# A change to a kernel

A Trainium2 kernel in raw Bass for eight cores. Each change is traced through the code before it is run; then its result is given, and at the end why.

## The inputs

From the reference program:

~~~python
D_MODEL = 1024
BATCH = 1
SEQ = 512
DEPTH = 2
GRID_W = 64
CTX_LEN = 256
N_MIXERS = 4
MIX_CONV = 0
MIX_POOL = 1
MIX_MLA = 2
MIX_CHUNK = 3
BRANCH = D_MODEL
EPS = 1e-6
CONV_WIDTH = 31
POOL_WINDOWS = (2, 4, 8, 16)
POOL_GROUP = BRANCH // len(POOL_WINDOWS)
MLA_HEADS = D_MODEL // 128
MLA_NOPE = 128
MLA_ROPE = 64
MLA_V = 128
MLA_Q_RANK = 3 * D_MODEL // 8
MLA_KV_RANK = D_MODEL // 4
MLA_KVC = MLA_KV_RANK + MLA_ROPE
MLA_SCALE = (MLA_NOPE + MLA_ROPE) ** -0.5
ROPE_THETA = 10000.0
Q_BLOCK = 128
CHUNK = 128
CHUNK_GROUPS = 8
CHUNK_GC = BRANCH // CHUNK_GROUPS
DEPTH_2 = 1
SB_HEADS = 16
SB_HEAD_DIM = 64
SB_WIDTH = SB_HEADS * SB_HEAD_DIM
RET_HEADS = 4
RET_QK_DIM = 256
RET_V_DIM = 2 * RET_QK_DIM
RET_QK_WIDTH = RET_HEADS * RET_QK_DIM
RET_V_WIDTH = RET_HEADS * RET_V_DIM
N_BRANCH = 2
BLOCK = 128
D_FF = -(-8 * D_MODEL // (3 * 256)) * 256
ROPE_BASE = 10000.0
N_MOD = 6
IN_WIDTH = 3 * SB_WIDTH + 2 * RET_QK_WIDTH + 2 * RET_V_WIDTH + N_BRANCH * D_MODEL
def setup_inputs(seed=0):
    out = dict(first_inputs(seed))
    for name, value in second_inputs(seed + 1).items():
        if name != "x":
            out[name + "_2"] = value
    return out
def setup_inputs(seed=0):
    import zlib
    import numpy as np
    out = dict(_drawn_inputs(seed))
    spreads = {}
    factors = {'norm_g': 3.2,
     'b_mod': 5.792,
     'cv_db': 8.0,
     'cv_ln_g': 7.122,
     'cv_ln_b': 8.0,
     'pl_scale': 5.311,
     'g_norm1_2': 13.561,
     'b_branch_2': 62.926,
     'g_norm2_2': 13.07,
     'g_final_2': 8.145}
    for name, (base, spread) in spreads.items():
        noise = np.random.default_rng([zlib.crc32(name.encode()), seed]).standard_normal(out[name].shape)
        drawn = base * np.exp(spread * noise) if base else spread * noise
        out[name] = jnp.asarray(drawn.astype(out[name].dtype))
    for name, factor in factors.items():
        out[name] = (out[name] * factor).astype(out[name].dtype)
    return out
~~~

## The kernel

This version passes the check below. Parts that the changes do not touch are left out, as marked.

~~~python
from contextlib import ExitStack
import numpy as np
import concourse.bass as bass
from concourse import mybir
P = 128
N_CORES = 8
D = 1024
T = 512
OWN = T // N_CORES
KB = D // P
TB = T // P
TILE_W = 256
# ... lines 13 to 25 left out
GROUPS = 4
# ... lines 27 to 35 left out
N_SB = N_POOL_OUT + 4
WIDE = ("sk", "sv", "rk")
STEPS = ("own_h", "late", "late_sum", "late_turn", "pick_h", "split", "scores", "after", "attend", "gain2", "rope", "gates", "ret_scores", "turn_h", "mix_h", "drain", "head_squares",
         "head_norm", "norm2", "final")
def plan():
    items = [("pick_h",), ("sk", 0), ("own_h",), ("sv", 0), ("late_sum", 3), ("sq", 0), ("late_turn", 8), ("split", 2), ("sq", 1), ("br", 0), ("scores", 0), ("late", 2)]
    fill = [("br", 1), ("br", 2), ("br", 3), ("rg", 0), ("rg", 1), ("rg", 2)]
    for g in range(GROUPS - 1):
        items += [("split", 2 * g + 3), ("late", 2), ("sk", g + 1), ("late", 2), ("after", g), fill[2 * g], ("attend", g)]
        items += [("split", 2 * g + 4), ("late", 2), ("sv", g + 1), fill[2 * g + 1], ("late_sum", 4 + g), ("scores", g + 1), ("late_turn", 9 + g)]
        items += [("late", 2)] if g < 2 else []
    items += [("rope",), ("gain2",), ("split", 9), ("rk", 0), ("after", 3), ("rq", 0), ("attend", 3), ("gates", "br")]
    items += [("split", 10), ("rk", 1), ("psb", 0), ("rq", 1), ("rg", 3), ("ret_scores", 0), ("split", 11), ("rk", 2), ("psb", 1)]
    items += [("rk", 3), ("ret_scores", 1), ("ret_scores", 2), ("turn_h", 0), ("ret_scores", 3)] + [("turn_h", q) for q in range(1, 4)]
# ... lines 50 to 57 left out
PLAN = plan()
TILES = [(item, part) for item in PLAN if item[0] not in STEPS for part in range(1 if item[0] in WIDE else 2)]
N_TILES = N_SB + len(TILES)
TILE_NO = {item: N_SB + i for i, (item, part) in enumerate(TILES) if part == 0}
WIDE_NO = {item: w for w, item in enumerate(i for i in PLAN if i[0] in WIDE)}
WIDE_TILE = [TILE_NO[item] for item in WIDE_NO]
PARTS = {"pret": 2, "ffo": 3}
def unit_of(item):
    return item[:2] if item[0] in PARTS else item
def is_first(item):
    return item[0] not in PARTS or item[2] == 0
def is_last(item):
    return item[0] not in PARTS or item[2] == PARTS[item[0]] - 1
UNIT_NO = {}
for _item in PLAN:
    if _item[0] not in WIDE and _item[0] not in STEPS and is_last(_item):
        UNIT_NO[unit_of(_item)] = len(UNIT_NO)
N_BANKS = 4
UNIT_BANK, UNIT_BEFORE, _in_bank = {}, {}, {}
for _item in PLAN:
    _u = unit_of(_item)
    if _item[0] not in WIDE and _item[0] not in STEPS and is_first(_item):
        _order = sorted(range(N_BANKS if UNIT_NO[_u] >= UNIT_NO[("rv", 0)] else 2), key=lambda i: _in_bank.get(i, -1))
        if _item[0] == "sq":
            _order = [2 + _item[1]]
        UNIT_BANK[_u], UNIT_BEFORE[_u] = _order[0], _in_bank.get(_order[0])
        _in_bank[_order[0]] = UNIT_NO[_u]
OWN_KB = KB // 2
def own_blocks(item, part):
    kb = FFB - 2 * KB if item[0] == "ffo" and is_last(item) else KB
    return min(OWN_KB, kb - OWN_KB * part)
def tile_floats(n):
    if n < N_SB or TILES[n - N_SB][0][0] in WIDE:
        return KB * TILE_W
    return own_blocks(*TILES[n - N_SB]) * 2 * TILE_W
RAW_SLOTS = 17
# ... lines 94 to 104 stand in the diff
def chunk_tile(chunk):
    return 2 + (chunk - N_FIRST) // 4
def raw_slot(n):
    return RAW_SLOT[n]
DMA_LOW = tuple(range(N_CONV + 3, N_CONV + 12))
RAW_USE, RAW_BEFORE = [], []
_uses = {}
for _n in range(N_TILES):
    _slot = raw_slot(_n)
    RAW_BEFORE.append(_uses[_slot][-1] if _slot in _uses else None)
    _uses.setdefault(_slot, []).append(_n)
    RAW_USE.append(len(_uses[_slot]))
MOD_G = 512
N_MOD_GROUPS = 12 * D // MOD_G
MOD_CHUNKS = 4
N_CHUNKS = MOD_CHUNKS * N_MOD_GROUPS
FIRST_GROUPS = 4
N_FIRST = MOD_CHUNKS * FIRST_GROUPS
FIRST_RING = 8
CHUNK_RING = 3
EARLY_RING = 5
MOD_SETS = ((0, 1), (1, 1), (2, 1), (3, 1), (4, 2), (6, 4), (10, 2), (12, 4), (16, 2), (18, 2), (20, 2), (22, 2))
MAX_SET = 4
M_CONV_GATE, M_POOL_NORM, M_POOL_GATE, M_MIX_NORM = (i + 1 for i in range(4, 8))
LATE_GROUP = 10
N_EARLY = MOD_CHUNKS * LATE_GROUP
N_LATE = N_CHUNKS - N_EARLY
def reads_of(g):
    return MOD_CHUNKS * g if g <= LATE_GROUP else N_EARLY + (g - LATE_GROUP) // 2
def set_of(g):
    return max(i for i, (first, _) in enumerate(MOD_SETS) if first <= g)
PAD_C = 31
PAD_W = 2 * PAD_C + 1
COLS = {}
_at = 0
for _name, _n in (("norm_g", 16), ("b_mod", 48), ("b_ada", 48), ("cv_db", 8), ("cv_ln_g", 8),
# ... lines 141 to 143 left out
    _at += _n
# ... lines 145 to 152 left out
def build_program(nc, w_stream, mod_stream, x_in, cols_in, const_in, rope_in, own_in, decay_in, out):
    with ExitStack() as ctx:
# ... lines 155 to 160 left out
        def sem(name):
            return ctx.enter_context(nc.semaphore(name))
        K = 1024
# ... lines 164 to 234 left out
        sbk = blocks(place("sbk", v1, 2 * T, F32), T)
# ... lines 236 to 244 left out
        rk = [blocks(place(f"rk_{i}", v1 + 4 * K * i, 2 * T, F32), T) for i in range(2)]
# ... lines 246 to 259 left out
        ps = ctx.enter_context(nc.psum_tensor("ps", [P, 2, 2, T], F32))
        at_ps = ctx.enter_context(nc.psum_tensor("at_ps", [P, 4, T], F32))
        ps_tok = ps[:, :, :, :].rearrange("p s m (h c) -> p s (m h) c", c=TILE_W)
        own_ps = [ps[:, s, m, 0:TILE_W] for s in (1, 0) for m in range(2)]
# ... lines 264 to 268 left out
        hk_banks = [[at_ps[:, r, :] for r in range(2)] if q == 2 else [ps[:, 0, r, :] for r in range(2)] for q in range(4)]
# ... lines 270 to 307 left out
        kv_first, kv_second, sbq_done = sem("kv_first_half"), sem("kv_second_half"), sem("sbq_done")
        z_done, stick_step, stick_ln = sem("z_done"), sem("stick_step"), sem("stick_ln")
        sp_split, after_done, a_exp = sem("sp_split"), sem("after_done"), sem("a_exp")
# ... lines 311 to 359 left out
        GRP_OUT = [ps[:, 0, m, :] for m in range(2)] + [at_ps[:, i, :] for i in range(4)] + [ps[:, 1, m, :] for m in range(2)]
        HALF = (slice(0, TILE_W), slice(TILE_W, T))
        def last_out(n, h):
            return [ps[:, out_bank(n), m, 0:TILE_W] if h == 0 else at_ps[:, 1 + m, 0:TILE_W] for m in range(2)]
        def last_stat(n, h):
            return at_ps[:, 0, 0:TILE_W] if h == 0 else ps[:, out_bank(n), 0, TILE_W:T]
        def raw_free(engine, n):
            if n < N_SB:
                split_done(engine, n)
            elif n in WIDE_TILE:
                split_done(engine, N_SB + WIDE_TILE.index(n))
            else:
                engine.wait_ge(tile_done, n + 1)
        slot_opens = {2: (h_lo_ready, 8 * 4), 3: (h_lo_ready, 8 * 5), 4: (h_lo_ready, 8 * 5), 5: (x_picked, N_CORES), 6: (x_picked, N_CORES)}
        slot_opens |= {i: (tile_done, TILE_NO[("rk", 2 + i % 2)] + 1) for i in range(7, 11)}
        slot_opens |= {i: (hk_turned, KB) for i in range(11, 15)}
        slot_opens |= {15: (s_decayed, RET_HEADS), 16: (mix_done, KB // 2)}
        block = ctx.enter_context(nc.Block())
        @block.sync
        def _(sp):
            sp.dma_start(cols[:, :], cols_in).then_inc(cols_in_s, 16)
            sp.dma_start(x_sb[:, 0:2, :], x_in[:, 0:2, :]).then_inc(x_in_s[0], 16)
            sp.dma_start(c_stage[:, :], const_in).then_inc(const_in_s, 16)
            for i in range(1, 4):
                sp.dma_start(x_sb[:, 2 * i:2 * i + 2, :], x_in[:, 2 * i:2 * i + 2, :]).then_inc(x_in_s[i], 16)
            def first_half(n):
                sp.dma_start(raw_at[n][:, 0:1024], w_stream[n, :, 0:1024]).then_inc(first_w_in[n], 16)
            def second_half(n):
                sp.dma_start(raw_at[n][:, 1024:2048], w_stream[n, :, 1024:2048]).then_inc(w_landed[n], 16)
            first_half(0)
            for c in range(N_FIRST):
                if c == 2 * MOD_CHUNKS:
                    first_half(1)
                if c == 3 * MOD_CHUNKS:
                    second_half(0)
                    second_half(1)
                if c >= FIRST_RING:
                    sp.wait_ge(mod_read, c - FIRST_RING + 1)
                sp.dma_start(first_slot(c), mod_stream[c // MOD_CHUNKS, c % MOD_CHUNKS]).then_inc(first_in[c % FIRST_RING], 16)
# ... lines 399 to 405 stand in the diff
                sp.dma_start(raw_at[slot][:, 0:floats], w_stream[n, :, 0:floats]).then_inc(w_landed[slot], 16)
            def load_chunk(c):
                slot = (c - N_FIRST) % EARLY_RING
                if c >= N_FIRST + EARLY_RING:
                    sp.wait_ge(mod_read, c - EARLY_RING + 1)
                else:
                    sp.wait_ge(mods_ready, FIRST_GROUPS)
                sp.dma_start(early_chunk[slot], mod_stream[c // MOD_CHUNKS, c % MOD_CHUNKS]).then_inc(chunk_in[slot], 16)
            load(2)
            load(3)
            for c in range(N_FIRST, N_FIRST + EARLY_RING):
                load_chunk(c)
            for n in range(4, N_TILES):
                load(n)
                for c in range(N_FIRST, N_EARLY - EARLY_RING):
                    if chunk_tile(c) == n - 2:
                        load_chunk(c + EARLY_RING)
        @block.gpsimd
        def _(pool):
            nc.gpsimd.memset(csil[:, :, :], 0.0).then_inc(csil_zeroed, 1)
            nc.gpsimd.memset(one_col[:, :], 0.0).then_inc(one_col_done, 1)
            pool.wait_ge(one_col_done, 1)
            nc.gpsimd.memset(one_col[:, PAD_C:PAD_C + 1], 1.0).then_inc(one_col_done, 1)
            for i, n in enumerate(DMA_LOW):
                pool.wait_ge(w_negated, i + 1)
                pool.dma_start(w_lo[:, n % 2].bitcast(F32), w_raw[:, n % 2], accum_op=ALU.add).then_inc(lo_added[n % 2], 16)
            for c in range(N_EARLY, N_CHUNKS):
                slot = (c - N_FIRST) % CHUNK_RING
                if c >= N_EARLY + CHUNK_RING:
                    pool.wait_ge(late_step, c - CHUNK_RING - N_EARLY + 1)
                else:
                    pool.wait_ge(mod_read, N_EARLY)
                pool.dma_start(mod_chunk[:, slot], mod_stream[c // MOD_CHUNKS, c % MOD_CHUNKS]).then_inc(late_in[slot], 16)
        @block.tensor
        def _(pe):
            def three(out_ap, a_hi, a_lo, b_hi, b_lo, start, stop, inc=None):
# ... lines 442 to 444 left out
                if inc is not None:
# ... lines 446 to 449 left out
            def tile(n, slot, src_hi, src_lo, before_block=None, ks=range(KB), first=True, last=True, finish=True,
# ... lines 451 to 454 left out
                if before_block is None:
# ... lines 456 to 458 left out
                for i, (m, k) in enumerate(steps):
                    if before_block is not None and m == 0:
                        before_block(k)
                    if quarter is not None and i and i % every == 0:
# ... lines 463 to 465 left out
                    three(ps[:, bank, m, :], w_hi[:, slot, k, c], w_lo[:, slot, k, c], src_hi[:, k, :], src_lo[:, k, :],
                          first and k == ks[0], last and k == ks[-1], inc)
                if quarter is not None:
                    quarter(True)
            def tile_lows_last(n, quarter, src_hi=h_hi, src_lo=h_lo):
                bank, slot = out_bank(n), n % 2
                high_done(pe, n)
                steps = [(m, k) for m in range(2) for k in range(KB)]
                for i, (m, k) in enumerate(steps):
# ... lines 475 to 477 left out
                    for part in (src_hi, src_lo):
                        nc.tensor.matmul(ps[:, bank, m, :], w_hi[:, slot, k, c], part[:, k, :], start=k == 0 and part is src_hi, stop=False,
                                         skip_group_check=True)
                split_done(pe, n)
                for i, (m, k) in enumerate(steps):
# ... lines 483 to 485 left out
                    last = nc.tensor.matmul(ps[:, bank, m, :], w_lo[:, slot, k, c], src_hi[:, k, :], start=False, stop=k == KB - 1,
# ... lines 487 to 514 left out
            def tile_by_halves(u, n, slot, between, m_done, amid=None):
                for h in range(2):
                    if h and amid is not None:
                        amid()
                    for k in range(KB):
                        pe.wait_ge(*((h_lo_ready, 8 * FILL[u] + k + 1) if h else (lo_half, 8 * (u - 2) + k + 1)))
                        for m in range(2):
                            c = slice(P * m, P * m + P)
                            three(ps[:, 0, m, HALF[h]], w_hi[:, slot, k, c], w_lo[:, slot, k, c], h_hi[:, k, HALF[h]], h_lo[:, k, HALF[h]],
# ... lines 524 to 533 left out
            def mod_step(c):
# ... lines 535 to 540 left out
                else:
                    slot, use = (c - N_FIRST) % EARLY_RING, (c - N_FIRST) // EARLY_RING
                    chunk = early_chunk[slot]
                    pe.wait_ge(chunk_in[slot], 16 * use + 16)
# ... lines 545 to 585 left out
            def late_quarters(n, quarter=None):
                count = [0]
                def step(last=False):
                    if quarter is not None:
# ... lines 590 to 623 left out
            def first_block(n, k):
# ... lines 625 to 630 left out
                for m in range(2):
                    c = slice(P * m, P * m + P)
                    three(ps[:, n, m, :], w_hi[:, n, k, c], w_lo[:, n, k, c], h_hi[:, k, :], h_lo[:, k, :], k == 0, k == KB - 1,
# ... lines 634 to 650 left out
            def conv_taps(j):
                pe.wait_ge(y_ready, 2 * j + 2)
                pe.wait_ge(diag_ready, 2 * j + 2)
                if j:
                    pe.wait_ge(conv_step, CONV_BEFORE[j])
                for m in range(2):
                    for i in range(PE_TAPS[j]):
                        t = CONV_W - PE_TAPS[j] + i
                        last = nc.tensor.matmul(at_ps[:, 1 + m, :], diag[:, diag_at[j % 2] + PE_TAPS[j] * m + i, :],
                                                ypad[:, m, t:t + T], start=(i == 0), stop=(i == PE_TAPS[j] - 1),
                                                skip_group_check=True)
                    last.then_inc(pe_taps_done, 1)
                    if m == 0 and mod_at[1] < set_of(LATE_GROUP) and mod_at[0] == MOD_CHUNKS * sum(MOD_SETS[mod_at[1]]):
                        mod_turn(mod_at[1])
                        mod_at[1] += 1
            def conv_sums(ks):
                for k in ks:
                    pe.wait_ge(conv_step, CONV_BEFORE[k // 2 + 1] - 1 + k % 2)
                    nc.tensor.matmul(at_ps[:, 0, :], mean_m[:, :], y_sb[:, k, :], start=(k == 0), stop=(k == KB - 1),
                                     skip_group_check=True).then_inc(conv_summed, 1)
            def third_ready(k):
                if k == 0:
                    pe.wait_ge(a_copied, 1)
                    pe.wait_ge(first_w_hi, 3)
                    pe.wait_ge(first_w_lo, 3)
                elif k == 4:
                    split_ready(2)
            for j in range(1, 4):
                for n in (N_CONV + 2 * j, N_CONV + 2 * j + 1):
                    if n in DMA_LOW:
                        tile_lows_last(n, mod_quarter)
                    else:
                        tile(n, n % 2, h_hi, h_lo, third_ready, quarter=mod_quarter)
                conv_taps(j - 1)
            tile_lows_last(N_CONV + 8, mod_quarter)
            conv_taps(3)
# ... lines 687 to 697 stand in the diff
            tile(N_CONV + 11, 1, h_hi, h_lo, quarter=square_all, every=2)
            update_tiles(N_CONV_OUT, 1, 2, src_hi=g_hi, src_lo=g_lo, ready=h_block(1))
            split_ready(N_POOL)
            tile_by_halves(2, N_POOL, 0, lambda: late_sum(0), (None, tile_done))
            for i in range(1, 8):
                tile_lows_last(N_POOL + i, late_quarters(N_POOL + i))
            assert mod_at == [N_EARLY, set_of(LATE_GROUP)]
            split_ready(N_GRP)
            for g in range(4):
                pe.wait_ge(g_lo_ready, 2 * g + 2)
                if g in (0, 3):
                    pe.wait_ge(gs_ready, 7 if g == 0 else 8)
                elif g == 1:
                    mod_turn(7)
                elif g == 2:
                    pe.wait_ge(mods_ready, 8)
                for m in range(2):
                    out_ap = GRP_OUT[2 * g + m]
                    for k in range(2):
                        c = slice(P * m, P * m + P)
                        three(out_ap, w_hi[:, 0, 2 * g + k, c], w_lo[:, 0, 2 * g + k, c], g_hi[:, 2 * g + k, :],
                              g_lo[:, 2 * g + k, :], k == 0, k == 1,
                              (tile_done if g == 3 and m == 1 else grp_done) if k == 1 else None)
            update_tiles(N_POOL_OUT, 3, 3, ready=h_block(3))
            def turn(u):
                pe.wait_ge(y_copied, u + 1)
                if u:
                    pe.wait_ge(y_taken, u)
                pe.wait_ge(mods_ready, turned[0])
                turned[1] = u + 1
                for c in range(2):
                    last = nc.tensor.transpose(turn_flat[:, P * c:P * c + P], y_copy[:, u % 2, P * c:P * c + P],
                                               eye_r[:, :].bitcast(F32))
                last.then_inc(y_turned, 1)
            def own_item(item, src, src0, ready):
                bank, before = UNIT_BANK[unit_of(item)], UNIT_BEFORE[unit_of(item)]
                if item[0] == "sq" and item[1] == 0:
                    pe.wait_ge(kv_first, 1)
                    pe.wait_ge(kv_second, 1)
                elif item == ("br", 0):
                    pe.wait_ge(kv_first, 2)
                    pe.wait_ge(kv_second, 2)
                if is_first(item) and before is not None:
                    pe.wait_ge(y_copied, before + 1)
                for part in range(2):
                    n = TILE_NO[item] + part
                    pe.wait_ge(w_landed[raw_slot(n)], 16 * RAW_USE[n])
                    blocks_here = own_blocks(item, part)
                    for kk in range(blocks_here):
                        k = OWN_KB * part + kk
                        if ready is not None:
# ... lines 749 to 759 left out
            def first_value_highs():
                high_done(pe, N_SB + 1)
                pe.wait_ge(root_ready, 4)
                for tb in range(2):
                    c = slice(P * tb, P * tb + P)
                    for k in range(KB):
                        for part in (h_hi, h_lo):
                            nc.tensor.matmul(ps_tok[:, 1, tb, :], part[:, k, c], w_hi[:, 0, k, :],
                                             start=tb == 0 and k == 0 and part is h_hi, stop=False, skip_group_check=True)
# ... lines 769 to 781 left out
            def wide_tile(item, between):
                kind, i, w = item[0], item[1], WIDE_NO[item]
                split_ready(N_SB + w)
                if kind == "rk" and i:
                    pe.wait_ge(rot_read, i)
                elif w > 1:
                    pe.wait_ge(kv_first, w)
                    pe.wait_ge(kv_second, w)
# ... lines 790 to 793 left out
                if item == ("sv", 0):
                    first_value_rest(between)
                    return
                if item == ("sk", 1):
                    pe.wait_ge(y_copied, UNIT_NO[("sq", 1)] + 1)
                for m, k in [(m, k) for m in range(2) for k in range(KB)]:
                    inc = (tile_done if m else block_done) if k == KB - 1 else None
                    if kind == "sv":
                        continue
                    c = slice(P * m, P * m + P)
                    three(ps[:, 0, m, :], hi[:, k, c], lo[:, k, c], h_hi[:, k, :], h_lo[:, k, :], k == 0, k == KB - 1, inc)
                    if m == 0 and k == KB - 1:
                        between()
                if kind == "sv":
# ... lines 808 to 815 left out
            def scores(g):
                pe.wait_ge(kv_first, 2 * g + 1)
                pe.wait_ge(kv_second, 2 * g + 1)
# ... lines 819 to 821 left out
                for j in range(TB):
                    c = slice(P * j, P * j + P)
                    for p in range(2):
                        nc.tensor.matmul(z_ps[:, j, P * p:P * p + P], sbk[:, p, c], sbq[:, 2 * g + p, :],
# ... lines 826 to 829 left out
            def subtract_after(g):
# ... lines 831 to 836 left out
                last.then_inc(after_done, 1)
            def attend(g):
                pe.wait_ge(a_exp, g + 1)
                pe.wait_ge(kv_first, 2 * g + 2)
                pe.wait_ge(kv_second, 2 * g + 2)
# ... lines 842 to 849 left out
            def ret_scores(h):
                pe.wait_ge(rk_done, 2 * h + 2)
                pe.wait_ge(rq_done, 2 * (h // 2) + 2)
                if h == 0:
                    pe.wait_ge(a_exp, GROUPS)
                elif h >= 2:
                    pe.wait_ge(s_decayed, h - 1)
                for j in range(TB):
                    for c in range(2):
                        k = slice(P * j, P * j + P)
                        last = nc.tensor.matmul(at_ps[:, h % 2, OWN * j:OWN * j + OWN], rk[h % 2][:, c, k], rq[:, h, c, :],
                                                start=j == 0 and c == 0, stop=j == TB - 1 and c == 1, skip_group_check=True)
                last.then_inc(s_done, 1)
            def turn_h(q):
# ... lines 864 to 871 left out
                for r in range(2):
                    bank = hk_banks[q][r]
                    for i in range(4):
                        tb, c = 2 * r + i // 2, i % 2
                        for part in (h_hi, h_lo):
                            last = nc.tensor.matmul(bank[:, P * i:P * i + P], part[:, 2 * q + c, P * tb:P * tb + P], eye_r[:, :],
                                                    start=i == 0 and part is h_hi, stop=i == 3 and part is h_lo, skip_group_check=True)
                    last.then_inc(hk_turned, 1)
            def mix_h(q):
                pe.wait_ge(hk_first, q + 1)
                pe.wait_ge(hk_second, q + 1)
                if q == 0:
                    pe.wait_ge(s_decayed, RET_HEADS)
                    pe.wait_ge(o_copied, 2 * GROUPS)
# ... lines 886 to 915 left out
            def own_source(kind, item):
                if kind in ("sq", "br", "rq", "rg"):
                    return h_own, 0, (h_own_ready, 1)
                if kind == "psb":
                    return osb, 0, (o_copied, 2 * GROUPS)
# ... lines 921 to 930 left out
            def flush():
                if pending is not None:
                    turn(pending)
            for item in PLAN:
# ... lines 935 to 938 left out
                elif kind not in STEPS:
                    src, src0, ready = own_source(kind, item)
                    if ready is not None:
# ... lines 942 to 970 left out
        def _(act):
            def split(n, slot):
                act.wait_ge(w_landed[slot], (n - slot) * 8 + 16)
                if n in DMA_LOW:
                    nc.scalar.activation(w_lo[:, slot], w_raw[:, slot], ACT.Copy, scale=-1.0).then_inc(w_negated, 1)
                nc.scalar.activation(w_hi[:, slot], w_raw[:, slot], ACT.Copy).then_inc(w_hi_done, 1)
            def done(n):
                act.wait_ge(tile_done, n + 1)
            def squares(u, k, src, dst=None, inc=sq_ready):
# ... lines 980 to 985 left out
                nc.scalar.activation(sq[:, k % SQ_RING, :] if dst is None else dst, src, ACT.Square).then_inc(inc, 1)
# ... lines 987 to 994 left out
            def norm_hi(u, n_free, ks=range(KB)):
                r, part = SHIFT[u]
                idx = NORM_NO[u]
                if n_free:
                    done(n_free - 1)
# ... lines 1000 to 1004 left out
            def update_steps(n0, u):
                for j in range(3):
                    done(n0 + j)
# ... lines 1008 to 1013 left out
            def norm_by_halves(n, u):
# ... lines 1015 to 1041 left out
                done(n)
# ... lines 1043 to 1045 left out
            def copy_set(i):
# ... lines 1047 to 1049 left out
                nc.scalar.activation(mod_copy[:, :], at_ps[:, 3, 0:TILE_W], ACT.Copy).then_inc(mod_copied, 1)
            def take_set(i):
                first, n = MOD_SETS[i]
                act.wait_ge(mod_summed, i + 1)
                nc.scalar.activation(set_cols(mods, first, n), set_ps(n), ACT.Copy).then_inc(mods_ready, 1)
# ... lines 1055 to 1064 left out
            def first_hi(n):
                act.wait_ge(first_w_in[n], 16)
                nc.scalar.activation(w_hi[:, n, 0:4], w_raw[:, n, 0:4], ACT.Copy).then_inc(first_w_hi, 1)
            def second_hi(n):
                act.wait_ge(w_landed[n], 16)
                nc.scalar.activation(w_hi[:, n, 4:8], w_raw[:, n, 4:8], ACT.Copy).then_inc(w_hi_done, 1)
# ... lines 1071 to 1084 left out
            for j in range(4):
                n = N_CONV + 2 * j
                done(n)
                if j:
                    act.wait_ge(y_ready, 2 * j)
                else:
                    act.wait_ge(w_landed[0], 32)
                    nc.scalar.activation(w_hi[:, 0, 0:4], w_raw[:, 0, 0:4], ACT.Copy).then_inc(first_w_hi, 1)
                    act.wait_ge(h_lo_ready, 8)
                nc.scalar.activation(sa[:, 0:2, :], ps[:, n % 2], ACT.Copy).then_inc(a_copied, 1)
                if j:
                    split(n + 2, n % 2)
                else:
                    nc.scalar.activation(w_hi[:, 0, 4:8], w_raw[:, 0, 4:8], ACT.Copy).then_inc(w_hi_done, 1)
                done(n + 1)
                nc.scalar.activation(sa[:, 2:4, :], ps[:, (n + 1) % 2], ACT.Sigmoid).then_inc(sig_ready, 1)
# ... lines 1101 to 1108 left out
                for m in range(2):
                    for i in range(PE_TAPS[j]):
                        c = COLS["dw"] + CONV_W * (2 * j + m) + CONV_W - PE_TAPS[j] + i
                        last = nc.scalar.activation(diag[:, diag_at[j % 2] + PE_TAPS[j] * m + i, :],
                                                    eye_r[:, :].bitcast(F32), ACT.Copy, scale=cols[:, c:c + 1])
# ... lines 1114 to 1118 left out
            def gate(j):
                n = N_CONV + 8 + j
                done(n)
                nc.scalar.activation(gs_sb[:, 2 * j:2 * j + 2, :], ps[:, n % 2], ACT.Silu).then_inc(gs_ready, 1)
# ... lines 1123 to 1134 left out
            for k in range(KB):
# ... lines 1136 to 1138 left out
                nc.scalar.activation(g_hi[:, k, :], y_sb[:, k, :], ACT.Copy).then_inc(h_hi_ready, 1)
# ... lines 1140 to 1143 left out
            for j in range(4):
                n = N_POOL + j
                done(n)
                if j:
                    act.wait_ge(g_lo_ready, 2 * j)
                nc.scalar.activation(vpad[:, :, POOL_PAD:POOL_PAD + T], ps[:, n % 2], ACT.Copy).then_inc(v_copied, 1)
                split(n + 2, n % 2)
                for m in range(2):
                    act.wait_ge(pooled, 2 * j + m + 1)
                    nc.scalar.activation(g_hi[:, 2 * j + m, :], pool_b[:, m, 0:T], ACT.Copy).then_inc(g_hi_ready, 1)
                if j == 0:
                    copy_set(6)
                elif j == 2:
                    take_set(6)
            for j in range(4):
                n = N_POOL + 4 + j
                done(n)
                if j == 3:
                    copy_set(7)
                nc.scalar.activation(gs_sb[:, 2 * j:2 * j + 2, :], ps[:, n % 2], ACT.Silu).then_inc(gs_ready, 1)
                split(n + 2, n % 2)
                if j == 3:
                    take_set(7)
            for k in range(KB):
                act.wait_ge(grp_y, k + 1)
                nc.scalar.activation(h_hi[:, k, :], sa[:, k % 4, :], ACT.Copy).then_inc(h_hi_ready, 1)
            done(N_GRP)
            split(N_GRP + 2, N_GRP % 2)
            update_steps(N_POOL_OUT, 3)
            def wide_split(w):
                n = WIDE_TILE[w]
                done(WIDE_TILE[w - 2])
                act.wait_ge(w_landed[raw_slot(n)], 16 * RAW_USE[n])
                nc.scalar.activation(w_hi[:, (w + 1) % 2], raw_wide[raw_slot(n)], ACT.Copy).then_inc(w_hi_done, 1)
            def wide_first(item):
                kind, i, w = item[0], item[1], WIDE_NO[item]
                if kind == "rk":
                    return
                act.wait_ge(block_done, w + 1)
                if i:
# ... lines 1184 to 1189 stand in the diff
                u = UNIT_NO[unit_of(item)]
                if u >= 2:
                    act.wait_ge(y_turned, u - 1)
                nc.scalar.activation(y_copy[:, u % 2, :], own_ps[UNIT_BANK[unit_of(item)]], ACT.Copy).then_inc(y_copied, 1)
            def own_rest(item):
                kind, i, u = item[0], item[1], UNIT_NO[unit_of(item)]
                if kind == "ff":
                    act.wait_ge(y_turned, u + 1)
                    if i:
                        act.wait_ge(y_taken, u)
                    nc.scalar.activation(f_silu[:, :, :], turn_ps.rearrange("p (c s) t -> p c s t", s=2)[:, :, 0, :],
                                         ACT.Silu).then_inc(f_silu_done, 1)
                elif kind in ("out", "ffo"):
                    act.wait_ge(x_new, (0 if kind == "out" else 2) + i + 1)
                    nc.scalar.activation(t_own[:, 4 * i:4 * i + 4, :], x_own[:, 4 * i:4 * i + 4, :], ACT.Square).then_inc(xo_sq, 1)
                    if kind == "ffo" and i == 0:
                        log_table()
            def softplus_log(g):
                act.wait_ge(z_done, g + 1)
                if g:
                    act.wait_ge(o_done, g)
                nc.scalar.activation(z_tmp[:, :], z_flat, ACT.Abs).then_inc(stick_step, 1)
                act.wait_ge(stick_step, 2 * g + 1)
                nc.scalar.activation(z_tmp[:, :], z_tmp[:, :], ACT.Exp, scale=-1.0).then_inc(stick_step, 1)
                act.wait_ge(stick_step, 2 * g + 2)
                nc.scalar.activation(z_tmp[:, :], z_tmp[:, :], ACT.Ln, bias=1.0).then_inc(stick_ln, 1)
            def attended(g):
                act.wait_ge(o_done, g + 1)
                for half in range(2):
                    r = slice(64 * half, 64 * half + 64)
                    nc.scalar.activation(osb[r, 2 * g:2 * g + 2, :], o_ps[r, :, r], ACT.Copy).then_inc(o_copied, 1)
            def inverse_own(src, dst, scale, stat, count, root, rs_sem):
                act.wait_ge(stat, count)
                nc.scalar.activation(dst, src, ACT.Ln, scale=scale, bias=eps_c[:, 0:1]).then_inc(root, 1)
                act.wait_ge(root, count)
                nc.scalar.activation(dst, dst, ACT.Exp, scale=-0.5).then_inc(rs_sem, 1)
            pending = later = None
            for item in PLAN:
                kind = item[0]
                if kind in WIDE:
                    if pending is not None:
                        own_rest(pending)
                    wide_first(item)
                    pending = None
                    if later is not None:
                        attended(later)
                        later = None
                elif kind not in STEPS:
                    done(TILE_NO[item] + 1)
                    if is_last(item):
                        copy_out(item)
                    if pending is not None:
                        own_rest(pending)
                    pending = item if is_last(item) else None
                    if later is not None:
                        attended(later)
# ... lines 1246 to 1251 stand in the diff
                    elif kind == "late_turn":
                        take_set(item[1])
                    elif kind == "scores":
                        softplus_log(item[1])
                    elif kind == "after":
                        act.wait_ge(after_done, item[1] + 1)
                        nc.scalar.activation(z_tmp[:, :], z_flat, ACT.Exp).then_inc(a_exp, 1)
                    elif kind == "attend":
                        later = item[1]
                    elif kind == "rope":
                        act.wait_ge(mods_ready, len(MOD_SETS))
                        act.dma_start(rope, rope_in).then_inc(rope_in_s, 16)
                        act.dma_start(decay, decay_in).then_inc(decay_in_s, 16)
                    elif kind == "turn_h":
                        q = item[1]
                        act.wait_ge(hk_turned, 2 * q + 1)
                        nc.scalar.activation(hk[q][:, 0:2, :].rearrange("p j d -> p (j d)"), hk_banks[q][0],
                                             ACT.Copy).then_inc(hk_first, 1)
                    elif kind == "mix_h":
                        q = item[1]
                        act.wait_ge(mix_done, q + 1)
                        nc.scalar.activation(mix[:, 2 * q:2 * q + 2, :, :], mix_bank(q).rearrange("p (k h t) -> p k h t", k=2, t=OWN),
                                             ACT.Copy).then_inc(mix_copied, 1)
                    elif kind == "gates" and item[1] == "br":
                        act.wait_ge(y_taken, UNIT_NO[("br", 3)] + 1)
                        nc.scalar.activation(gates[:, :, :], gates[:, :, :], ACT.Sigmoid).then_inc(gates_done, 1)
                    elif kind == "gates":
                        act.wait_ge(y_taken, UNIT_NO[("rg", 3)] + 1)
                        nc.scalar.activation(rg[:, :, :], rg[:, :, :], ACT.Silu).then_inc(gates_done, 1)
                        log_table()
                    elif kind == "head_squares":
                        h = item[1]
                        act.wait_ge(y_taken, UNIT_NO[("rv", h)] + 1)
                        if h:
                            act.wait_ge(head_stat, h)
                        nc.scalar.activation(head_sq[:, :, :], o_raw[:, 4 * h:4 * h + 4, :], ACT.Square).then_inc(head_sq_done, 1)
# ... lines 1288 to 1301 left out
                    elif kind == "drain" and pending is not None:
# ... lines 1303 to 1305 left out
        def _(dve):
            def split(n, slot):
                assert n not in DMA_LOW
                dve.wait_ge(w_hi_done, n + 1)
                nc.vector.tensor_tensor(w_lo[:, slot], w_raw[:, slot], w_hi[:, slot].bitcast(F32), ALU.subtract).then_inc(w_lo_done, 1)
            def done(n):
                dve.wait_ge(tile_done, n + 1)
            def low(dst, src, hi, inc, scale=None):
                if scale is None:
# ... lines 1315 to 1343 left out
            def add_squares(u, j):
                before = 5 * (u - 2)
                for k in (2 * j, 2 * j + 1):
                    dve.wait_ge(sq_ready, 8 * u + k + 1)
                    if k == 0:
                        continue
# ... lines 1350 to 1372 left out
            def update_steps(n0, u, gate, x0, late_ops):
                r, part = GATE[gate]
                dve.wait_ge(mods_ready, {"conv": M_CONV_GATE, "pool": M_POOL_GATE}[gate])
                for j in range(3):
# ... lines 1377 to 1379 left out
                    for m in range(2):
                        done(n)
                        k = 2 * j + m
                        c = mod_col(r, part, k)
                        nc.vector.scalar_tensor_tensor(x_sb[:, k, :], ps[:, out_bank(n), m, :], mods[:, c:c + 1], x_sb[:, k, :],
# ... lines 1385 to 1480 left out
            for j in range(4):
# ... lines 1482 to 1486 left out
                done(n + 1)
# ... lines 1488 to 1503 left out
            done(N_CONV_OUT - 2)
# ... lines 1505 to 1533 left out
            for j in range(4):
                n = N_POOL + j
                win = 2 << j
                done(n)
# ... lines 1538 to 1547 left out
                assert src is pool_a
# ... lines 1549 to 1570 left out
            for j in range(4):
                n = N_POOL + 4 + j
                done(n)
# ... lines 1574 to 1577 left out
            def group_y(k):
                if k == 7:
                    done(N_GRP)
# ... lines 1581 to 1591 left out
            done(N_GRP - 1)
# ... lines 1593 to 1610 left out
                    src, sel = x_sb[:, :, OWN * c:OWN * c + OWN], own_const[:, O_SEL + c:O_SEL + c + 1]
                    if c == 0:
                        nc.vector.tensor_scalar(x_own[:, :, :], src, sel, None, ALU.mult).then_inc(x_picked, 1)
                    else:
                        dve.wait_ge(x_picked, c)
                        nc.vector.scalar_tensor_tensor(x_own[:, :, :], src, sel, x_own[:, :, :], ALU.mult, ALU.add).then_inc(x_picked, 1)
            def own_h():
                for c in range(N_CORES):
                    src, sel = rs[:, OWN * c:OWN * c + OWN], own_const[:, O_SEL + c:O_SEL + c + 1]
                    if c == 0:
                        nc.vector.tensor_scalar(rs_own[:, :], src, sel, None, ALU.mult).then_inc(rs_picked, 1)
                    else:
                        dve.wait_ge(rs_picked, c)
                        nc.vector.scalar_tensor_tensor(rs_own[:, :], src, sel, rs_own[:, :], ALU.mult, ALU.add).then_inc(rs_picked, 1)
                dve.wait_ge(x_picked, N_CORES)
                mark(nc.vector.tensor_tensor(x_gain[:, :, :], x_own[:, :, :], along(gp[:, :], OWN), ALU.mult))
                dve.wait_ge(rs_picked, N_CORES)
                settle()
                mark(nc.vector.tensor_tensor(t_own[:, :, :], x_gain[:, :, :], over(rs_own[:, :], KB), ALU.mult))
                settle()
                c = mod_col(SHIFT[3][0], SHIFT[3][1], 0)
                nc.vector.tensor_tensor(h_own[:, :, :], t_own[:, :, :], along(mods[:, c:c + KB], OWN), ALU.add).then_inc(h_own_ready, 1)
            update_steps(N_POOL_OUT, 3, "pool", 8, (3, 3, 0))
            dve.wait_ge(x_updated, 2 * KB)
            def wide_split(w):
                slot = raw_slot(WIDE_TILE[w])
                dve.wait_ge(w_hi_done, N_SB + w + 1)
                nc.vector.tensor_tensor(w_lo[:, (w + 1) % 2], raw_wide[slot], w_hi[:, (w + 1) % 2].bitcast(F32),
                                        ALU.subtract).then_inc(w_lo_done, 1)
            def own_shift(shift_col):
                halves = [slice(KB // 2 * i, KB // 2 * i + KB // 2) for i in range(2)]
                for i, ks in enumerate(halves):
                    mark(nc.vector.tensor_tensor(t_own[:, ks, :], x_gain[:, ks, :], over(rs_own[:, :], KB // 2), ALU.mult))
                settle()
                for i, ks in enumerate(halves):
# ... lines 1646 to 1651 stand in the diff
                        dve.wait_ge(rope_in_s, 16)
                    a, b, cos, sin = ps[:, 0, 0, :], ps[:, 0, 1, :], rope[:, 0, :], rope[:, 1, :]
                    mark(nc.vector.tensor_tensor(rt[:, 0, :], a, cos, ALU.mult))
                    mark(nc.vector.tensor_tensor(rt[:, 2, :], b, sin, ALU.mult))
                    mark(nc.vector.tensor_tensor(rt[:, 1, :], a, sin, ALU.mult))
                    nc.vector.tensor_tensor(rt[:, 3, :], b, cos, ALU.mult).then_inc(rot_read, 1)
                    settle()
                    dve.wait_ge(*((z_done, GROUPS), (o_done, GROUPS), (s_done, 1), (s_done, 2))[i])
                    nc.vector.tensor_tensor(rk[i % 2][:, 0, :], rt[:, 0, :], rt[:, 2, :], ALU.subtract).then_inc(rk_done, 1)
                    dve.wait_ge(rot_read, i + 1)
                    nc.vector.tensor_tensor(rk[i % 2][:, 1, :], rt[:, 1, :], rt[:, 3, :], ALU.add).then_inc(rk_done, 1)
                    dve.wait_ge(rk_done, 2 * i + 2)
                    return
                if i:
                    dve.wait_ge(z_done if kind == "sk" else o_done, i)
                if kind == "sk":
                    nc.vector.tensor_copy(sbk[:, 1, :], ps[:, 0, 1, :]).then_inc(kv_second, 1)
                else:
                    nc.vector.tensor_copy(sbv[:, 2:4, :], ps_tok[:, 0 if i else 1, 2:4, :]).then_inc(kv_second, 1)
            def update_own(u, i, gate):
                c = mod_col(gate[0], gate[1], 4 * i)
                bs = slice(4 * i, 4 * i + 4)
                nc.vector.tensor_tensor(y_sum[:, u % 2], turn_ps, along(mods[:, c:c + 4], OWN), ALU.mult).then_inc(y_taken, 1)
                dve.wait_ge(y_taken, u + 1)
                nc.vector.tensor_tensor(x_own[:, bs, :], x_own[:, bs, :], y_sum[:, u % 2], ALU.add).then_inc(x_new, 1)
                dve.wait_ge(x_new, (0 if gate == GATE_OUT else 2) + i + 1)
                g = COLS["g_final"] + 4 * i
                gain_col = gp2[:, bs] if gate == GATE_OUT else cols[:, g:g + 4]
                mark(nc.vector.tensor_tensor(x_gain[:, bs, :], x_own[:, bs, :], along(gain_col, OWN), ALU.mult))
            def take(item):
                kind, i, u = item[0], item[1], UNIT_NO[unit_of(item)]
                turned = turn_ps
                bs = slice(4 * i, 4 * i + 4)
                dve.wait_ge(y_turned, u + 1)
                if kind == "br":
# ... lines 1687 to 1705 left out
                elif kind == "psb":
# ... lines 1707 to 1734 left out
            for item in PLAN:
                kind = item[0]
                if kind in WIDE:
                    if pending is not None:
# ... lines 1739 to 1741 left out
                elif kind not in STEPS:
                    if pending is not None:
                        take(pending)
                    pending = item if is_last(item) else None
                else:
# ... lines 1747 to 1783 left out
                    elif kind == "drain" and pending is not None:
# ... lines 1785 to 1793 left out
def _shape_constants():
# ... lines 1795 to 1815 left out
    for c in range(N_CORES):
# ... lines 1817 to 1821 left out
        own.append(np.ascontiguousarray(np.concatenate([sel, mask, (f(RK_SCALE) * rope[:, :, mine]).reshape(P, -1)], axis=1)))
        d = np.where(diff >= 0, np.exp(np.maximum(diff, 0)[None] * log_gamma[:, None, None]), 0).astype(f)
        decay.append(np.ascontiguousarray(d.reshape(RET_HEADS, TB, P, OWN).transpose(2, 0, 1, 3)))
    return const, rope, own, decay
def kernel(**inputs):
# ... lines 1827 to 1841 left out
    by_kind = {kind: w_in[:, p:q] for kind, p, q in zip(("sq", "sk", "sv", "rq", "rk", "rv", "rg", "br"), cuts[:-1], cuts[1:])}
    by_kind |= {"psb": a["w_proj_sb_2"][0], "out": a["w_out_2"][0], "pret": a["w_proj_ret_2"][0], "ffo": a["w_ffn_out_2"][0]}
    wide_tiles = {kind: _weight_tiles(by_kind[kind]) for kind in WIDE}
    for item, part in TILES:
        kind, j = item[:2]
        if kind in WIDE:
            tiles.append(wide_tiles[kind][j].reshape(P, -1))
            continue
# ... lines 1850 to 1859 left out
        tiles.append(tile.reshape(P, -1))
# ... lines 1861 to 1887 left out
~~~

## The check

Each version is built for the chip and then run in the instruction-level simulator with its race detector on. The run must end, and the outputs must be finite and agree with the reference within bounds. A version can fail by a data race, a semaphore race, a deadlock, NaN or inf, wrong values, a read of memory that it has not written, or a refusal by the build. The simulator fills memory that was never written with NaN and refuses most reads of bytes that still belong to an earlier tile.

## Change 1, to the kernel above

~~~diff
--- before.py
+++ after.py
@@ -94,11 +94,16 @@
 FIRST_SLOTS = (2, 1, 3, 4, 0, 5, 6)
 def after_tile(item):
     return TILE_NO[item] + (0 if item[0] in WIDE else 1)
-SLOT_OPENS = {after_tile(("rk", 2)) + 8: (8, 10), after_tile(("rk", 3)) + 10: (7, 9), after_tile(("rk", 3)) + 12: (15, 11, 12, 13, 14),
-              after_tile(("rk", 3)) + 17: (16,)}
+SLOT_OPENS = {after_tile(("rk", 2)) + 9: (8, 10), after_tile(("rk", 3)) + 11: (7, 9), after_tile(("rk", 3)) + 13: (15, 11, 12, 13, 14),
+              after_tile(("rk", 3)) + 18: (16,)}
+LENT_TILE = TILE_NO[("psb", 1)]
+LENT_SLOT = 16
 RAW_SLOT = [n % 2 for n in range(N_SB + 2)]
 _order = list(FIRST_SLOTS)
 for _n in range(N_SB + 2, N_TILES):
+    if _n == LENT_TILE:
+        RAW_SLOT.append(LENT_SLOT)
+        continue
     _order = list(SLOT_OPENS.get(_n, ())) + _order
     RAW_SLOT.append(_order[0])
     _order = _order[1:] + _order[:1]
@@ -399,7 +404,11 @@
             sp.dma_start(own_const[:, :], own_in).then_inc(own_in_s, 16)
             def load(n):
                 slot, floats = raw_slot(n), tile_floats(n)
-                if RAW_BEFORE[n] is not None:
+                if n == LENT_TILE:
+                    sp.wait_ge(after_done, GROUPS)
+                elif RAW_BEFORE[n] == LENT_TILE:
+                    sp.wait_ge(*slot_opens[slot])
+                elif RAW_BEFORE[n] is not None:
                     raw_free(sp, RAW_BEFORE[n])
                 else:
                     sp.wait_ge(*slot_opens[slot])
@@ -687,11 +696,13 @@
             tile_lows_last(N_CONV + 9, mod_quarter)
             conv_sums(range(6))
             tile_lows_last(N_CONV + 10, mod_quarter)
-            conv_sums(range(6, KB))
             assert mod_at == [N_EARLY, set_of(LATE_GROUP)]
-            squared = []
+            summed, squared = [], []
             def square_all(last=False):
-                if not squared:
+                if not summed:
+                    conv_sums(range(6, KB))
+                    summed.append(True)
+                elif not squared:
                     for k in range(KB):
                         norm_stat(1, k)
                     squared.append(True)
@@ -1184,6 +1195,9 @@
                     act.wait_ge(z_done if kind == "sk" else o_done, i)
                 if kind == "sk":
                     nc.scalar.activation(sbk[:, 0, :], ps[:, 0, 0, :], ACT.Copy).then_inc(kv_first, 1)
+                    if i == 0:
+                        done(WIDE_TILE[w])
+                        nc.scalar.activation(sbk[:, 1, :], ps[:, 0, 1, :], ACT.Copy).then_inc(kv_second, 1)
                 else:
                     nc.scalar.activation(sbv[:, 0:2, :], ps_tok[:, 0 if i else 1, 0:2, :], ACT.Copy).then_inc(kv_first, 1)
             def copy_out(item):
@@ -1246,6 +1260,9 @@
                         later = None
                 else:
                     if kind == "split":
+                        if item[1] == 10 and later is not None:
+                            attended(later)
+                            later = None
                         wide_split(item[1])
                     elif kind == "late_sum":
                         copy_set(set_of(LATE_GROUP + 2 * item[1]))
@@ -1646,6 +1663,10 @@
                     nc.vector.tensor_tensor(h_own[:, ks, :], t_own[:, ks, :], along(shift_col[:, ks], OWN), ALU.add).then_inc(h_ffn_ready, 1)
             def wide_second(item):
                 kind, i, w = item[0], item[1], WIDE_NO[item]
+                if item == ("sk", 0):
+                    return
+                if item == ("sv", 0):
+                    dve.wait_ge(kv_second, 1)
                 done(WIDE_TILE[w])
                 if kind == "rk":
                     if i == 0:
~~~

### Trace

1. The hunks in order.
 - Slot table: four `SLOT_OPENS` keys grow by one. `LENT_TILE = TILE_NO[("psb", 1)]` gets slot 16 without taking a turn of `_order`.
 - `load`: the lent tile waits `after_done >= 4`. The next tile in its slot waits `slot_opens[16]`.
 - PE: `conv_sums(range(6, KB))` moves into the first quarter call of tile `N_CONV + 11`. It touches `at_ps[:, 0]`, `conv_step`, `conv_summed`.
 - ACT `wide_first`: for `("sk", 0)` it also copies `ps[:, 0, 1]` to `sbk[:, 1]` and increments `kv_second`.
 - ACT `split`: at item 10, a waiting `attended` runs before `wide_split(10)`. It touches `o_ps`, `osb`, `o_copied`.
 - DVE `wide_second`: returns for `("sk", 0)`, and waits `kv_second >= 1` at `("sv", 0)`.

2. Slot numbering. Let R be the tile number of `("rk", 2)`. The plan continues `("psb", 1)`, `("rk", 3)`, so the lent tile is R+1, its second part R+2, and rk 3 is R+3. The new keys are R+9, R+14, R+16 and R+21; none equals R+1, so the `continue` skips no opening. Up to tile R nothing changes. Tile R+2 now takes the slot R+1 had, and each later tile n takes what n-1 had, because each key moved by one too. Slot 16 enters the ring at R+21. Could a load now wait for a consumer behind itself? Every ring load waits for what the load one tile earlier used to wait for, or for an earlier owner. Slots 8 and 10 wait for tile R, slots 7 and 9 for R+3, all well before the loading tile. That adds no cycle.

3. Sizes and views. The lent tile has `own_blocks` = 4, so 4 * 2 * 256 = 2048 floats, 8 KiB, the size of any narrow tile that used slot 16 before. Wide rk 3 is also 2048 floats and remains in the seven-slot ring 0 to 6, since the first opening is at R+9. A missing `raw_wide` entry is therefore not implied.

4. Slot 16 counts. `RAW_USE` of the lent tile is 1, so PE waits `w_landed[16] >= 16`; tile R+21 has use 2 and waits 32. For R+21, `RAW_BEFORE` is the lent tile and the load waits `mix_done >= 4`. Is the PE read of R+1 over by then? PE reads it at psb 1, before any `mix_h`, and the Trainium skill (TensorE) states that matmuls complete in program order. `mix_done` is the count ACT awaits as `q + 1` after PE's `mix_h(q)`. The second DMA is thus behind the first DMA's full count, PE's wait and PE's reads. Later users go through `raw_free`. Neither overwriting nor mixed increments remain.

5. Can the lent load stall the stream? SP waits for `subtract_after(3)`, which the plan places after rk 0. All tiles up to rk 0 were issued before R+1, and the psb 0, rq 1, rg 3 and rk 2 tiles too. The chunk loads that remain are issued on other triggers. `after_done` reaches 4 without tile R+1. No deadlock.

6. What lives in slot 16 between the fourth `after_done` and psb 1? The placement is left out. The final opening at `mix_done` 4 says the bytes belong to something `mix_h` reads. If that is `hk`, ACT writes it only after `hk_turned >= 2 * q + 1`; PE's `turn_h` comes after psb 1 in its queue, so the lent tile has been read. If it were the decayed scores, head 0 would be written near `ret_scores(0)`, before psb 1. Attention operands read by `subtract_after` are finished at `after_done` 4, but `z_tmp`, written by the following Exp, would not be. The printed lines show no such overlap; this stays the unverified place.

7. `conv_sums` moved. Tile `N_CONV + 11` has 16 steps, `every=2`: calls at i = 2, 4, ..., 14 and a last `quarter(True)`. The call at 2 does sums k = 6 and 7, the call at 4 all eight `norm_stat(1, k)`, the rest nothing. The chain of sums keeps `start` at k = 0 and `stop` at k = 7 in `at_ps[:, 0]`; the tile writes `ps` bank 1. By the Trainium skill (PSUM), `first_mm` clears bits only in its own bank, so tile 11's start does not disturb the open sums.

8. Could tile 11 now need something that waits for the eight sums? It needs its own weights and the bank read by ACT's `gate(1)`. Its low part comes from the Pool DMA after `w_negated`, since `N_CONV + 11` is in `DMA_LOW`. `gate(1)` needs only tile 9. ACT lines 1123 to 1134 are left out, so the order of the split against the norm work is not printed. The statistics were already awaited inside this tile by squares, so ACT had to free tile 11 before `gate(3)`. `conv_step` for k = 6, 7 comes from convolution work whose PE taps finished before tile 9. No cycle is shown.

9. `("sk", 0)`. ACT waits `block_done >= 1`, copies bank (0,0), increments `kv_first`, waits tile 0's `tile_done`, copies bank (0,1), increments `kv_second` to 1. Both copies are float32 PSUM to SBUF, legal on ACT. Does PE need ACT between the two halves? With w = 0 the split is already done and no own unit is pending yet, so `between` has no earlier turn to await. The `tile_done` follows.

10. Two engines now increment `kv_second`. DVE's increment for sv 0 comes after `dve.wait_ge(kv_second, 1)`, so 1 can only mean ACT and 2 only both. PE for sq 0 waits 1 and 1 before overwriting `ps[:, 0, 0]`; br 0 waits 2 and 2. `sbk[:, 1]` is next written by DVE at sk 1 after `z_done >= 1`, which follows PE's scores, which waited for `kv_second >= 1`. That closes both the buffer and the count.

11. DVE loses `done(WIDE_TILE[0])` before `own_h`. That step reads `rs`, `own_const`, `x_own`, `gp` and `mods`, and writes `rs_own`, `x_gain`, `t_own`, `h_own`. Its input waits `x_picked` and `rs_picked` remain. The tile in flight reads h and w; h is still needed by sv 0, so the `own_h` outputs cannot lawfully occupy it.

12. `attended(3)` early. The plan gives attend 3, gates br, split 10, rk 1; `later` is 3 at split 10. ACT waits `o_done >= 4`. PE's `attend(3)` needs, among its waits, `a_exp` 4, already issued by ACT, and the values of group 3. It does not need split 10. Afterwards `later` is None, so rk 1 does not repeat it; `o_copied` still ends at 8 before psb 0 and `mix_h(0)` read that count.

13. The riskiest new access is the DMA of the lent tile into slot 16, guarded by `sp.wait_ge(after_done, GROUPS)` in front and `slot_opens[16]` behind. The address map that would settle its front edge is not printed, which leaves a possible data race as the main alternative. The mixed `kv_second` and the moved waits all close, so the forecast is that the version passes.

Verdict before the run: it passes the check (chance of passing: 76 in 100).

### Result

The version passed the check.

## Why change 1 passed

A near version failed with a semaphore race:

~~~text
SemaphoreRace: PE (I-2902) waits for semaphore $209 kv_second_half >= 1, which can be met by Activation (I-5457) (incremented it to 1) and also by DVE (I-6904) (incremented it to 2): on hardware the wait may pass after either.
~~~

From that version to this one:

~~~diff
--- before.py
+++ after.py
@@ -1666,4 +1666,6 @@
                 if item == ("sk", 0):
                     return
+                if item == ("sv", 0):
+                    dve.wait_ge(kv_second, 1)
                 done(WIDE_TILE[w])
                 if kind == "rk":
~~~

The easiest place to break is `kv_second`, which now has two incrementing engines. For `("sk", 0)` ACT runs `nc.scalar.activation(sbk[:, 1, :], ps[:, 0, 1, :], ACT.Copy).then_inc(kv_second, 1)`. For `("sv", 0)` DVE copies `sbv[:, 2:4, :]` and also increments `kv_second`.

The line that keeps this right is `dve.wait_ge(kv_second, 1)` at `("sv", 0)`. DVE cannot add its count until ACT's has arrived, so 1 means the key copy and 2 means both. PE's `pe.wait_ge(kv_second, 1)` before `("sq", 0)` and in `scores(0)` then has one meaning.

The near version differs only by that wait. Its DVE was left with `done(WIDE_TILE[w])`, a count from PE. That shows the value tile finished, not that ACT copied the key half. The message fits: PE (I-2902) waits `>= 1`, which Activation (I-5457) or DVE (I-6904) could meet. I-2902 is likely the wait before `("sq", 0)`, since that is the first wait for 1 in PE's plan order.

Before the change both increments came from DVE, in its own queue order. The rule that a wait must not also be reachable by an increment ordered neither after the wait nor after the increments it counts fits the message. The ordering that satisfies it comes from the code.

The trace in hindsight. The forecast was right, and step 10 decided it: it named the two incrementing engines and the wait that orders them. Step 2 is loosely worded on the ring loads: load R+11 now waits for tile R+2, where load R+10 used to wait for tile R+1. The distance of nine tiles is unchanged, so its conclusion stands.

Step 6 rested on a left-out address map and guessed what occupies the slot. Step 3 did not establish which narrow tiles used the slot before. Step 8 rested on left-out ACT lines, and step 11 on an argument about live buffers rather than on printed addresses. The pass settles these doubts for the simulator's checks only; a run on a chip is not run.

To carry over. When a copy and its semaphore increment move to another engine while the old engine still increments the same semaphore, check, for each wait that relies on the lower count, that the old engine's next increment is ordered after the moved one or after that wait.
